# A change to a kernel

A Trainium2 kernel in raw Bass. Each change is traced through the code before it is run; then its result is given, and at the end why.

## The inputs

From the reference program:

~~~python
D_MODEL = 1024
BATCH = 1
SEQ = 256
DEPTH = 2
D_CONV = D_MODEL
CONV_GROUPS = 8
SHORT_CONV_K = 3
D_RNN = D_MODEL
RNN_HEADS = 4
RNN_HEAD_DIM = D_RNN // RNN_HEADS
RNN_CONV_K = 4
LRU_C = 8.0
N_BRANCH = 2
D_FF = 2816
D_IN = 3 * D_CONV + 2 * D_RNN + N_BRANCH * D_MODEL
SPLITS = (D_CONV, 2 * D_CONV, 3 * D_CONV, 3 * D_CONV + D_RNN, 3 * D_CONV + 2 * D_RNN)
ALPHA = (2.0 * DEPTH) ** 0.25
BETA = (8.0 * DEPTH) ** -0.25
LN_EPS = 1e-5
CTX_LEN = 256
GRID_W = 64
NORM_EPS = 1e-6
HY_WIDTH = 1024
HY_SHORT = 3
HY_EMB = 33
HY_BANDS = (HY_EMB - 1) // 2
HY_HIDDEN = 64
HY_TARGET = 1e-2
HY_SHORT_DECAY_PCT = 0.3
HY_LONG_DECAY_PCT = 1.5
ATT_HEADS = 8
ATT_KV_HEADS = 2
HEAD_DIM = 128
ATT_WIDTH = ATT_HEADS * HEAD_DIM
Q_BLOCK = 128
ROPE_THETA = 10000.0
EVEN_MIX = HY_WIDTH + ATT_WIDTH
EVEN_SPLITS = (3 * HY_WIDTH, HY_WIDTH, ATT_WIDTH, ATT_KV_HEADS * HEAD_DIM, ATT_KV_HEADS * HEAD_DIM, ATT_WIDTH)
EVEN_IN = sum(EVEN_SPLITS)
ML_HEADS = 8
ML_QK = 128
ML_V = 256
def setup_inputs(seed=0):
    out = dict(first_inputs(seed))
    for name, value in second_inputs(seed + 1).items():
        if name != "x":
            out[name + "_2"] = value
    return out
def setup_inputs(seed=0):
    import zlib
    import numpy as np
    out = dict(_drawn_inputs(seed))
    spreads = {}
    factors = {'b_merge': 4.488,
     'rc_b': 3.362,
     'rg_b': 8.0,
     'g_pre_2': 3.146,
     'g_post_2': 3.855,
     'e_conv_b_2': 5.447,
     'e_filt_freq_2': 8.0,
     'e_q_norm_2': 8.0,
     'e_k_norm_2': 8.0,
     'o_conv_b_2': 60.568,
     'o_head_norm_2': 23.979}
    for name, (base, spread) in spreads.items():
        noise = np.random.default_rng([zlib.crc32(name.encode()), seed]).standard_normal(out[name].shape)
        drawn = base * np.exp(spread * noise) if base else spread * noise
        out[name] = jnp.asarray(drawn.astype(out[name].dtype))
    for name, factor in factors.items():
        out[name] = (out[name] * factor).astype(out[name].dtype)
    return out
~~~

## The kernel

This version passes the check below. Parts that the changes do not touch are left out, as marked.

~~~python
from contextlib import ExitStack
import concourse.bass as bass
import numpy as np
from concourse import mybir
F32 = mybir.dt.float32
I32 = mybir.dt.int32
F32R = mybir.dt.float32r
ACT = mybir.ActivationFunctionType
ALU = mybir.AluOpType
P = 128
D = 1024
KT = D // P
SEQ = 256
RT = SEQ // P
# ... lines 15 to 18 left out
HEADS = 4
# ... lines 20 to 30 left out
SBUF_END = 229368
# ... lines 32 to 45 left out
GRID_W = 64
NORM_EPS = 1e-6
# ... lines 48 to 53 left out
MLC = 10
# ... lines 55 to 87 left out
def number_blocks():
    block, half, n, h = {}, {}, 0, 0
# ... lines 90 to 103 left out
def hi_slots():
    slot, before, after, last = {}, {}, {}, {}
# ... lines 106 to 117 left out
        last[s] = h
# ... lines 119 to 121 left out
def plan_layer(l):
    uses, count, pair = {}, [0] * 8, [0]
    last = l == DEPTH - 1
# ... lines 125 to 159 left out
    for h in range(HEADS):
# ... lines 161 to 163 left out
    for h in range(HEADS):
# ... lines 165 to 177 left out
    if last:
# ... lines 179 to 189 left out
def plan_banks():
    segments = {
        "start": (1, in_turn(*[("turn", b, b) for b in range(4)])),
        **{("layer", l): (1, plan_layer(l)) for l in range(DEPTH)},
        "even": (1, in_turn(
            *[("pre", k, k) for k in range(KT)], ("sp", 3, 0, 0), ("sp", 3, 1, 3),
# ... lines 196 to 211 left out
        "odd_y": (1, in_turn(*[("y", r, h, 4 * h + r) for r in range(RT) for h in range(2)])),
# ... lines 213 to 215 left out
    for name, (times, uses) in segments.items():
        per = [sum(b == bank for bank, _ in uses.values()) for b in range(8)]
        table[name] = {key: (bank, count[bank] + n, per[bank]) for key, (bank, n) in uses.items()}
        count = [c + times * p for c, p in zip(count, per)]
    return table
def build(nc, weights, mods, cols, lnrows, consts, cols2, hy_consts, filt, gate_w, ctx_rows, x, out):
    plan = plan_banks()
    n_blocks = weights.shape[0]
    with ExitStack() as ctx:
        def sb(name, shape, dt=F32):
            return ctx.enter_context(nc.sbuf_tensor(name, shape, dt))
        def sem(name):
            return ctx.enter_context(nc.semaphore(name))
        at = [ctx.enter_context(nc.sbuf_tensor("floor", [P, 8], F32)) and 16544]
# ... lines 230 to 238 left out
        xrow = place("xrow", [P, 4, D])
        at[0] += 4 * 2 * HALF
        w_hi = place("w_hi", [P, HI, HALF], F32R, xrow_at + 4 * RT * D)
        z_at, z = at[0], place("z", [P, RT, D])
        bcast_at, bcast = at[0], place("bcast", [P, 2, D])
# ... lines 244 to 260 left out
        rs = place("rs", [P, 56])
# ... lines 262 to 268 left out
        arena = place("arena", [P, (SBUF_END - arena_at) // 32 * 8])
# ... lines 270 to 273 left out
        gt_lo = place("gt_lo", [P, FT, SEQ], F32R, arena_at + 4 * FT * SEQ)
        top = [0]
        def part(n, *dims):
            view = arena[:, top[0]:top[0] + n]
            top[0] += n
            if len(dims) == 2:
# ... lines 280 to 285 stand in the diff
        ctmp = part(1024, 4, SEQ)
        ut_at, ut = arena_at + 4 * top[0], part(2048, KT, SEQ)
        xct_at, xct = arena_at + 4 * top[0], part(2048, KT, SEQ)
        th_i_at, th_i = arena_at + 4 * top[0], part(2048, KT, SEQ)
        th_r_at, th_r = arena_at + 4 * top[0], part(2048, KT, SEQ)
        a_t_at, a_t = arena_at + 4 * top[0], part(2048, KT, SEQ)
        gy_at, gy = arena_at + 4 * top[0], part(2048, KT, SEQ)
        mod_w = arena[:, top[0]:top[0] + BLK].rearrange("p (k n) -> p k n", k=KT)
        vacc = arena[:, top[0] + BLK:top[0] + BLK + 2048].rearrange("p (s c n) -> p s c n", s=2, c=2)
# ... lines 295 to 302 left out
        mt_hi = place("mt_hi", [P, KT, SEQ], F32R, th_r_at)
# ... lines 304 to 308 left out
        spec = part(4 * D, 4, D)
# ... lines 310 to 315 left out
        window = part(2 * D, 2, D)
        f_abs = window
        filt_sb = place("filt_sb", [P, FILTCOLS], F32, arena_at + 4 * top[0])
        f_mag = part(2 * D, 2, D)
        top[0] = FT * SEQ * 2
        sin_out, sin_in = ([part(SEQ)[0:HY_HIDDEN, :] for _ in range(2)] for _ in range(2))
        mod_at = (SBUF_END - arena_at) // 32 * 8 - 512
        mod_rows = arena[0:2, mod_at:mod_at + 512]
        f_sum = place("f_sum", [P, 2, D], F32, xt_at)
        f_dif = place("f_dif", [P, 2, D], F32, xt_at + 8 * D)
        erow = arena[:, second:second + 4 * D].rearrange("p (r n) -> p r n", r=4)
        dump = arena[:, second + 4 * D:second + 5 * D]
# ... lines 328 to 356 left out
        g_i, g_b, g_c, g_m, g_t, g_u = (part(ROWS) for _ in range(6))
        hi_parts = ((6, g_at), (4, bcast_at + 4 * D), (4, cv_at), (2, z_at + 4 * 3 * 512))
# ... lines 359 to 375 left out
        gw_hi = place("gw_hi", [P, KT, P], F32R, dec_at + 4 * KT * P)
        yrow = arena[:, top[0]:top[0] + 4 * D].rearrange("p (r n) -> p r n", r=4)
# ... lines 378 to 386 left out
        banks = ctx.enter_context(nc.psum_tensor("banks", [P, 8, 512], F32))
        yacc = banks[:, 4:8, :].rearrange("p (r h) n -> p r (h n)", r=RT)
        wt_in = [sem(f"wt_in{s}") for s in range(RING)]
        full = [sem(f"full{b}") for b in range(8)]
        free = [sem(f"free{b}") for b in range(8)]
        x_in = sem("x_in")
# ... lines 393 to 398 stand in the diff
        xc_done = sem("xc_done")
        gate_done = sem("gate_done")
        m2_done = sem("m2_done")
        root_done = sem("root_done")
        hg_done = sem("hg_done")
        x_hi_done = sem("x_hi_done")
        w_hi_done = sem("w_hi_done")
        w_lo_done = sem("w_lo_done")
        w_used = sem("w_used")
        m_done = sem("m_done")
        names = ("ctx_in", "hy_in", "gw_in", "cond_done", "unfolded", "mod_in", "vmod_in", "vmod_done", "ssq_done", "gain_done", "gcol_done",
                 "sin_in", "sin_out", "f_done", "abs_in", "abs_out", "conv_done", "copied", "th_done", "hg_in",
                 "prod_done", "mix_done", "sq_done", "root2", "kn_done", "k_done", "qg_done", "rope_done", "row_ok",
                 "p_done", "pn_done", "post_ss", "post_done", "gates_done", "rows_done", "qk_conv", "qk_th",
                 "qk_done", "dm_done", "dec_done", "pml_done", "den_in", "ml_th", "ml_ss_in", "ml_ss", "hn_done",
                 "ut_done", "gate_exp", "gate_ab", "gate_in", "gate_log", "gate_rows", "dec_zero", "ct_in", "em_in", "t_done", "even_free", "x2_hi", "x2_split", "mix_hi",
                 "mix_split", "root_x", "row_act", "row_dve", "gw_hi", "gw_split", "mt_hi", "mt_split")
        S2 = {name: sem(name) for name in names}
        sp_exp = sem("sp_exp")
        sp_abs = sem("sp_abs")
        out_done = sem("out_done")
        block = ctx.enter_context(nc.Block())
        def uses_before(i, key):
            if key[0] == "layer":
                bank, n, _ = plan["layer", i][key[1:]]
                return bank, n
            bank, n, per = plan[key[0]][key[1:]]
# ... lines 426 to 443 left out
        def spectrum_key(p):
            return (DEPTH - 1, "layer", "sp", p) if p < 3 else (0, "even", "sp", p)
# ... lines 446 to 472 left out
        def second_used(eng, h):
# ... lines 474 to 478 left out
            elif kind == "oy":
                filled(eng, 0, "odd_y", "y", RT - 1, rest[0] // 2)
# ... lines 481 to 490 left out
        def half_used(eng, h):
# ... lines 492 to 499 left out
            elif kind == "rg":
                filled(eng, l, "layer", "rg", HEADS - 1, side)
# ... lines 502 to 513 left out
        def _(sp):
            sp.dma_start(xrow[:, 0:RT, :], x.rearrange("o (r p) d -> p (o r) d", p=P)).then_inc(x_in, 16)
            sp.dma_start(cr[:, 0:P], consts[:, 0:P]).then_inc(id_in, 16)
            first = weights[0].rearrange("p (k n) -> p k n", k=KT)
            for side, arrived in ((0, w0_in), (1, wt_in[0])):
                sp.dma_start(ring[:, 0, :, side * SEQ:(side + 1) * SEQ], first[:, :, side * SEQ:(side + 1) * SEQ])\
                    .then_inc(arrived, 16)
            sp.dma_start(cr[:, P:CRCOLS], consts[:, P:CRCOLS]).then_inc(c_in, 16)
            sp.dma_start(c2[:], cols2).then_inc(c_in, 16)
            sp.dma_start(colsb[:], cols).then_inc(c_in, 16)
            for n in range(1, n_blocks):
                if n >= RING:
                    block_used(sp, n - RING)
                sp.dma_start(ring[:, n % RING], weights[n].rearrange("p (k n) -> p k n", k=KT)).then_inc(
                    wt_in[n % RING], 16)
                l, kind, *rest = block_keys[n]
                if l < DEPTH and (kind, *rest) in (("down", 0, 2), ("up", 1, 0), ("down", 1, 2)):
                    m = 3 * l + (("down", 0, 2), ("up", 1, 0), ("down", 1, 2)).index((kind, *rest))
                    if m >= 5:
                        continue
                    if m:
                        filled(sp, *mod_key("mrow", m - 1))
                    if kind == "up":
                        sp.wait_ge(m_done, 4 * l + 4)
                    else:
                        sp.wait_ge(S2["vmod_done"], FFN_ORDER.index(FFN_MODS[l, rest[0]][-1]) + 1)
                    sp.dma_start(mod_w, mods[m].rearrange("p (k n) -> p k n", k=KT)).then_inc(S2["mod_in"], 16)
            for r in range(RT):
                sp.wait_ge(S2["post_done"], 4 + r + 1)
                sp.dma_start(out[:, r * P:(r + 1) * P, :].rearrange("o p d -> p (o d)"), xrow[:, r, :])\
                    .then_inc(out_done, 16)
            sp.wait_ge(out_done, 16 * RT)
        @block.gpsimd
        def _(pool):
            nc.gpsimd.memset(cv_pad[:], 0.0).then_inc(ready, 1)
            nc.gpsimd.memset(xr_pad[:], 0.0).then_inc(ready, 1)
            for s in free:
                pool.sem_inc(s, 1)
            for l in range(DEPTH):
                for n in range(3):
                    if 3 * l + n:
# ... lines 555 to 557 left out
                    for i in range(2):
                        pool.dma_start(bcast[:, i, :], lnrows[l * 6 + 2 * n + i:l * 6 + 2 * n + i + 1, :]
                                       .to_broadcast([P, D])).then_inc(row_in, 16)
# ... lines 561 to 570 left out
                    if l == DEPTH - 1 and n == 2:
                        filled(pool, *mod_key("mrow", 4))
                        pool.dma_start(hyw[:], hy_consts[:, 0:HYW]).then_inc(S2["hy_in"], 16)
                        pool.dma_start(window[:].rearrange("p a b -> p (a b)"), hy_consts[:, HYW:HYW + 2 * D])\
# ... lines 575 to 577 left out
                        pool.dma_start(xrow[:, RT:2 * RT, :], ctx_rows.rearrange("o (r p) d -> p (o r) d", p=P))\
# ... lines 579 to 584 left out
        def _(pe):
# ... lines 586 to 594 left out
            def columns_half(l, x_h, x_l, *key, split=None):
                h = HALF_OF[(l,) + key]
                b = take(pe, l, "layer", *key)
                _, hi, lo = half_views(h)
# ... lines 599 to 627 left out
            def gates(l):
                his, los = zip(*(half_views(HALF_OF[l, "rg", side])[1:] for side in range(2)))
                for h in range(HEADS):
                    pe.wait_ge(xc_done, l * HEADS + h + 1)
# ... lines 632 to 645 left out
            def mod_row(m, ks):
# ... lines 647 to 657 left out
                b, _ = uses_before(key[0], key[1:])
# ... lines 659 to 668 left out
            def turn(l, n):
                m = 3 * l + n
                for r in range(RT):
                    mod_row(m, range(r * KT // 2, (r + 1) * KT // 2))
                    for k in range(KT):
# ... lines 674 to 679 left out
                        mm = nc.tensor.transpose(
                            banks[:, k // 2, (k % 2) * SEQ + r * P:(k % 2) * SEQ + (r + 1) * P],
                            xrow[:, r, k * P:(k + 1) * P], ident)
# ... lines 683 to 694 left out
            def rows(l, n, src_hi, src_lo, kind, *key, halves, depth, ready, between=None):
                def products(h, r, u, low):
                    _, hi, lo = half_views(h)
                    half, k = (u0[h] + u) // depth, (u0[h] + u) % depth
                    out = yacc[:, r, half * 512:(half + 1) * 512]
# ... lines 700 to 703 left out
                    if low and k == depth - 1:
                        mm.then_inc(full[4 + 2 * r + half], 1)
# ... lines 706 to 731 left out
            def take_rows(l, n):
                for r in range(RT):
                    for half in range(2):
                        take(pe, l, "layer", "y", n, r, half)
# ... lines 736 to 761 left out
                        released(pe, l, "layer", "up", f, k // 2, 1)
                rows(l, 2 * f, gt_hi, gt_lo, "down", f, halves=DOWN_HALVES, depth=FT, ready=product_ready,
                     between=filters if (l, f) == (DEPTH - 1, 1) else None)
            def group(out, pairs, done=None):
                for n, (lhs, rhs) in enumerate(pairs):
                    mm = nc.tensor.matmul(out, lhs, rhs, start=n == 0, stop=n == len(pairs) - 1)
# ... lines 768 to 773 stand in the diff
                pe.wait_ge(free[b], 1)
            for r in range(RT):
                for k in range(KT):
                    mm = nc.tensor.transpose(banks[:, k // 2, (k % 2) * SEQ + r * P:(k % 2) * SEQ + (r + 1) * P],
# ... lines 778 to 783 stand in the diff
                    pe.wait_ge(S2["cond_done"], 1)
                    pe.wait_ge(c_in, 48)
                turn(l, 0)
                for h in range(HEADS):
                    pair(l, x_hi, x_lo, "cv", h, split=None if h else l * 3 + 1)
                    if h == 0:
# ... lines 790 to 795 left out
                pe.wait_ge(S2["ut_done"], l * HEADS + HEADS)
# ... lines 797 to 805 left out
                rows(l, 1, mt_hi, mt_lo, "wo", halves=4, depth=KT, ready=merged_ready)
# ... lines 807 to 810 left out
            def tile_t(out, h, t, cols_n=ROWS, c0=0, ready=None):
                _, hi, lo = half_views(h)
                part_, cols_ = slice(t * P, (t + 1) * P), slice(c0, c0 + cols_n)
                hi_ready(h)
                for k in range(KT):
                    if ready is not None:
                        ready(k)
                    nc.tensor.matmul(out, hi[:, k, part_], x2_hi[:, k, cols_], start=k == 0, stop=False)
                    nc.tensor.matmul(out, hi[:, k, part_], x2_lo[:, k, cols_], start=False, stop=False)
                lo_ready(h)
                for k in range(KT):
                    mm = nc.tensor.matmul(out, lo[:, k, part_], x2_hi[:, k, cols_], start=False, stop=k == KT - 1)
                return mm
            def tile_r(out, h, r):
                _, hi, lo = half_views(h)
                rows_ = slice(r * P, (r + 1) * P)
# ... lines 827 to 834 left out
            def turn_all(src):
                for r in range(4):
                    pe.wait_ge(S2[("row_act", "row_dve")[r % 2]], r // 2 + 1)
# ... lines 838 to 843 left out
            def turn_segment(w):
                for r in range(2):
                    pe.wait_ge(S2[("row_act", "row_dve")[r]], 2 + w + 1)
                    for k in range(KT):
                        if r == 0 and k % 2 == 0:
                            take(pe, 0, "odd", "pre", w, k // 2)
                        b = plan["odd"]["pre", w, k // 2][0]
                        c0 = (k % 2) * SEQ + r * P
                        mm = nc.tensor.transpose(banks[:, b, c0:c0 + P], yrow[:, 2 * w + r, k * P:(k + 1) * P], ident)
# ... lines 853 to 963 left out
            def out_half(seg, kind, j, side, s_hi, s_lo, tiles, key, ready):
                h, half_k = j // 2, j % 2
                first, last = half_k == 0 and side == 0, half_k == 1 and side == 1
                n = HALF_OF[DEPTH, kind, j, side]
                _, hi, lo = half_views(n)
# ... lines 969 to 978 left out
                if last:
# ... lines 980 to 982 left out
                    for r in range(tiles):
# ... lines 984 to 986 left out
                        mm.then_inc(full[plan[seg]["y", *key(h, r)][0]], 1)
# ... lines 988 to 1000 left out
            def even_half(j, side):
                out_half("even_y", "ey", j, side, lambda k, rows_: mixt_hi[:, k, rows_],
                         lambda k, rows_: mixt_lo[:, k, rows_], 4, lambda h, r: (h, r),
                         lambda k: pe.wait_ge(S2["mix_split"], k + 1))
# ... lines 1005 to 1048 left out
            pe.wait_ge(S2["gw_split"], 1)
            def gate_columns(b, w):
                cols_ = slice(w * SEQ, (w + 1) * SEQ)
# ... lines 1052 to 1112 left out
            def odd_half(j, side):
                out_half("odd_y", "oy", j, side, lambda k, rows_: mt2_hi[k // 2][:, k % 2, rows_],
                         lambda k, rows_: mt2_lo[:, k, rows_], RT, lambda h, r: (r, h),
                         lambda k: pe.wait_ge(S2["mt_split"], k // 2 + 1))
            for i in range(ML_HEADS):
# ... lines 1118 to 1125 left out
                for half in range(2):
                    b = take(pe, i, "ml", "s", half)
                    for j in range(2):
                        kt = 2 * (1 - half) + j
# ... lines 1130 to 1165 left out
        def _(act):
# ... lines 1167 to 1174 left out
            def weights_hi(h):
# ... lines 1176 to 1183 left out
                raw, hi, _ = half_views(h)
# ... lines 1185 to 1225 left out
            nc.scalar.activation(small[:, 16:32], small[:, 0:16], ACT.Exp).then_inc(sp_exp, 1)
            for l in range(DEPTH):
                half_b, half_m, decay = half_bs[:, l, :], half_ms[:, l, :], decays[:, l, :]
# ... lines 1229 to 1233 left out
                for h in range(HEADS):
# ... lines 1235 to 1243 left out
                    if l * HEADS + h:
                        act.wait_ge(xc_done, l * HEADS + h)
# ... lines 1246 to 1248 left out
                def merge_gate(q, side):
                    b = filled(act, l, "layer", "yg", q, side)
                    k = 4 * (q % 2) + 2 * side
                    for j in range(2):
                        kk = 8 * (q // 2 - 1) + k + j
                        last = nc.scalar.activation(th_g[:, kk, :], banks[:, b, j * SEQ:(j + 1) * SEQ],
                                                    ACT.Tanh, scale=0.5, bias=half_m[:, kk:kk + 1])
                    last.then_inc(free[b], 1)
# ... lines 1257 to 1262 stand in the diff
                            after(l, "rg", gate)
                        b = filled(act, l, "layer", "rg", h, gate)
                        for j in range(2):
                            k = 2 * h + j
# ... lines 1267 to 1281 stand in the diff
                                     ACT.Sqrt, scale=-1.0).then_inc(root_done, 1)
                for q in range(2):
                    for side in range(2):
                        if q + side:
                            after(l, "yg", q, side)
                        b = filled(act, l, "layer", "yg", q, side)
# ... lines 1288 to 1309 left out
            def squared(r):
                copy(dump, xrow[:, r, :], S2["ssq_done"], ACT.Square, accum_out=rs[:, r:r + 1])
# ... lines 1312 to 1328 left out
            act.wait_ge(S2["root_x"], 1)
            copy(erow[:, 0, :], xrow[:, 0, :], S2["row_act"], scale=rs[:, 28:29])
            spectra(2)
            copy(erow[:, 2, :], xrow[:, 2, :], S2["row_act"], scale=rs[:, 30:31])
            act.wait_ge(S2["gain_done"], 1)
            for k in range(0, KT, 2):
# ... lines 1335 to 1337 left out
                for w in range(2):
                    x = A.activation(xt[:, k, w * SEQ:(w + 1) * SEQ], banks[:, b, w * SEQ:(w + 1) * SEQ],
                                     ACT.Identity, scale=gain[:, 0, k, w:w + 1], bias=mod[:, 0, k, w:w + 1])
# ... lines 1341 to 1347 left out
            def gain_copy(w, h):
                b = filled(act, 0, "even", "gg", w, h)
                copy(bcast[:, w, h * 512:(h + 1) * 512], banks[:, b, :], free[b])
            for i in range(KT):
# ... lines 1352 to 1366 left out
                copy(z512[:, 0, :], banks[:, b, :], S2["th_done"], ACT.Tanh, scale=0.5)
# ... lines 1368 to 1376 left out
            def query(h):
                b = filled(act, h, "heads", "q")
                copy(q_sb[:, h % 2, :], banks[:, b, :], None, ACT.Copy, scale=c2[:, C2["qk"]:C2["qk"] + 1])
# ... lines 1380 to 1390 left out
            for t in range(2):
                b = filled(act, 0, "kv", "kss", t)
                act.wait_ge(S2["row_ok"], t + 1)
                copy(banks[:, b, :], banks[:, b, :], S2["root2"], ACT.Sqrt, scale=1.0)
# ... lines 1395 to 1398 left out
            def weights_exp(h, rows_):
                for r in rows_:
                    act.wait_ge(S2["p_done"], 4 * h + r + 1)
                    b = plan["heads"]["s", r][0]
# ... lines 1403 to 1405 left out
                    copy(p_sb[:, r % 2, 0:n], banks[:, b, 0:n], free[b], ACT.Exp, scale=rs[:, 4 + r:5 + r],
                         bias=rs[:, 8 + r:9 + r], accum_out=rs[:, 12 + r:13 + r])
# ... lines 1408 to 1457 left out
            def row_squares(r):
                act.wait_ge(S2["post_done"], r + 1)
# ... lines 1460 to 1463 left out
            act.wait_ge(S2["root_x"], 2)
# ... lines 1465 to 1467 left out
            def segment(w):
                cols_ = slice(w * SEQ, (w + 1) * SEQ)
                for q in range(4):
                    if q % 2 == 0:
                        b = filled(act, 0, "odd", "pre", w, q)
                        for k in (2 * q, 2 * q + 1):
                            x = A.activation(xt[:, k, cols_], banks[:, b, (k % 2) * SEQ:(k % 2 + 1) * SEQ], ACT.Identity,
                                             scale=gain[:, 1, k, w:w + 1], bias=mod[:, 1, k, w:w + 1])
# ... lines 1476 to 1484 left out
            act.wait_ge(S2["root_x"], 3)
# ... lines 1486 to 1530 left out
            for i in range(ML_HEADS):
# ... lines 1532 to 1554 left out
                for d in range(2):
                    for r in range(2):
                        x = A.activation(dec[:, d, 2 + r, r * P:(r + 1) * P], dmask[:, d, r * P:(r + 1) * P], ACT.Exp,
                                         scale=-1.0, bias=ml_c[:, MLC + 4 * d + 2 + r:MLC + 4 * d + 3 + r])
# ... lines 1559 to 1582 left out
        def _(dve):
# ... lines 1584 to 1620 left out
            def filters(q):
# ... lines 1622 to 1625 left out
                elif q in (4, 5):
                    t = q - 4
                    for c in range(4):
                        b = filled(dve, DEPTH - 1, "layer", "f3", t, c)
                        cols_ = slice((c % 2) * 512, (c % 2 + 1) * 512)
# ... lines 1631 to 1657 left out
            def rsqrt(dst, var, tmp):
                v.tensor_scalar(dst.bitcast(I32), var.bitcast(I32), -0.5, float(0x5F3759DF), ALU.mult, ALU.add)
                for _ in range(3):
# ... lines 1661 to 1669 left out
            def row_sum(l, n, r, half, alpha):
                cols_ = slice(half * 512, (half + 1) * 512)
                b = filled(dve, l, "layer", "y", n, r, half)
                v.scalar_tensor_tensor(z[:, r, cols_], xrow[:, r, cols_], alpha, banks[:, b, :], ALU.mult, ALU.add)\
                    .then_inc(free[b], 1)
                v.drain()
                v.bn_stats(stats[:, r, half, :], z[:, r, cols_])
# ... lines 1677 to 1679 left out
            def norm(l, n, alpha, eps):
                for r in range(RT):
# ... lines 1682 to 1689 left out
                    v.tensor_scalar(y.bitcast(I32), var.bitcast(I32), -0.5, float(0x5F3759DF), ALU.mult, ALU.add)
                    for _ in range(3):
# ... lines 1692 to 1698 left out
                    halves = [slice(half * 512, (half + 1) * 512) for half in range(2)]
                    for cols_ in halves:
                        v.scalar_tensor_tensor(xrow[:, r, cols_], z[:, r, cols_], mv[:, r, 0:1], bcast[:, 0, cols_],
                                               ALU.subtract, ALU.mult)
                    v.drain()
                    for cols_ in halves:
                        x = v.scalar_tensor_tensor(xrow[:, r, cols_], xrow[:, r, cols_], y, bcast[:, 1, cols_],
# ... lines 1706 to 1757 left out
            def log1p(dst, y, tmp, tmp2):
# ... lines 1759 to 1767 left out
                for odd in (13.0, 11.0, 9.0, 7.0, 5.0, 3.0, 1.0):
                    v.drain()
                    v.tensor_tensor(dst, dst, tmp2, ALU.mult)
                    v.drain()
                    v.tensor_scalar(dst, dst, 2.0 / odd, None, ALU.add)
# ... lines 1773 to 1778 stand in the diff
            for h in range(HI):
                weights_lo(h)
            dve.wait_ge(c_in, 48)
            lcs = colsb[:].rearrange("p (l c) -> p l c", l=DEPTH)
            ap = lcs[:, :, LCOL["a_param"]:LCOL["a_param"] + 8]
# ... lines 1784 to 1795 left out
            for l in range(DEPTH):
# ... lines 1797 to 1804 left out
                for h in range(HEADS):
                    two = slice(2 * h, 2 * h + 2)
# ... lines 1807 to 1847 left out
                for h in range(HEADS):
                    if h == HEADS - 1:
                        for gate in range(2):
                            after(l, "rg", gate)
                    dve.wait_ge(gate_done, l * HEADS + h + 1)
                    two = slice(2 * h, 2 * h + 2)
                    v.tensor_tensor(ctmp[:, 0:2, :], a_t[:, two, :], a_t[:, two, :], ALU.mult)
                    v.scalar_tensor_tensor(th_i[:, two, :], th_i[:, two, :], 1.0, xct[:, two, :], ALU.add, ALU.mult)
                    v.drain()
                    v.scalar_tensor_tensor(th_r[:, two, :], ctmp[:, 0:2, :], 1.0, th_r[:, two, :], ALU.add,
# ... lines 1858 to 1861 left out
                v.memset(th_r[:, :, 0:1], 1.0)
                v.drain()
                v.scalar_tensor_tensor(th_i[:].rearrange("p a b -> p (a b)"), th_i[:].rearrange("p a b -> p (a b)"),
                                       0.5, th_r[:].rearrange("p a b -> p (a b)"), ALU.mult, ALU.mult)
                v.drain()
                after(l, "yg", 0, 1)
                for k in range(KT):
                    v.tensor_tensor_scan(th_r[:, k, :], a_t[:, k, :], th_i[:, k, :], 0.0, ALU.mult, ALU.add)
# ... lines 1870 to 1875 left out
                v.tensor_tensor(a_t[:].rearrange("p a b -> p (a b)"), th_r[:].rearrange("p a b -> p (a b)"),
                                gy[:].rearrange("p a b -> p (a b)"), ALU.mult)
                split(hg_hi[:], hg_lo[:], a_t[:]).then_inc(hg_done, 1)
# ... lines 1879 to 1890 left out
                for q in range(2):
                    for side in range(2):
                        b = filled(dve, l, "layer", "or", q, side)
                        k = 4 * q + 2 * side
                        two = slice(k, k + 2)
# ... lines 1896 to 1901 left out
                        split(mt_hi[:, two, :], mt_lo[:, two, :], mt[:, two, :]).then_inc(m_done, 1)
# ... lines 1903 to 1928 left out
            v.reciprocal(rs[:, 32:40], banks[:, b, 0:8]).then_inc(free[b], 1)
# ... lines 1930 to 1935 left out
            v.drain().then_inc(S2["root_x"], 1)
            for r in (1, 3):
                v.tensor_scalar(erow[:, r, :], xrow[:, r, :], rs[:, 28 + r:29 + r], None, ALU.mult)\
                    .then_inc(S2["row_dve"], 1)
# ... lines 1940 to 2073 left out
            def mix_split(*tiles):
                for k in tiles:
                    dve.wait_ge(S2["mix_hi"], k + 1)
                    v.tensor_tensor(mixt_lo[:, k, :], mixt[:, k, :], mixt_hi[:, k, :].bitcast(F32), ALU.subtract)\
                        .then_inc(S2["mix_split"], 1)
# ... lines 2079 to 2126 left out
            def gained(seg, h, tiles, key, layer):
                for r in range(tiles):
                    b = plan[seg]["y", *key(h, r)][0]
                    dve.wait_ge(S2["post_ss"], 8 * layer + h * tiles + r + 1)
                    v.tensor_tensor(yrow[:, r, h * 512:(h + 1) * 512], banks[:, b, :],
                                    bcast[:, r // RT, h * 512:(h + 1) * 512], ALU.mult)
            def post(seg, tiles, key, layer):
                for p in range(tiles // 2):
                    for r in (2 * p, 2 * p + 1):
                        b = plan[seg]["y", *key(1, r)][0]
                        dve.wait_ge(S2["post_ss"], 8 * layer + tiles + r + 1)
                        v.tensor_tensor(yrow[:, r, 512:1024], banks[:, b, :], bcast[:, r // RT, 512:1024], ALU.mult)
                    ss = rs[:, 16 + 4 * p:20 + 4 * p].rearrange("p (r h) -> p r h", h=2)
                    mean, y = rs[:, 24:26], rs[:, 4:6]
                    v.tensor_tensor(mean, ss[:, :, 0], ss[:, :, 1], ALU.add)
                    v.drain()
                    for r in (2 * p, 2 * p + 1):
                        for h in range(2):
                            dve.sem_inc(free[plan[seg]["y", *key(h, r)][0]], 1)
                    v.tensor_scalar(mean, mean, 1.0 / D, 4 * NORM_EPS, ALU.mult, ALU.add)
                    if p:
                        dve.wait_ge(S2["ssq_done"], 6)
                        v.tensor_scalar(rs[:, 26:28], rs[:, 0:2], 1.0 / D, NORM_EPS, ALU.mult, ALU.add)
                        v.drain()
                        root(rs[:, 4:8], rs[:, 24:28], rs[:, 12:16], rs[:, 8:12])
                        v.drain().then_inc(S2["root_x"], 1)
                        v.tensor_scalar(yrow[:, 1, :], xrow[:, 1, :], rs[:, 7:8], None, ALU.mult)\
                            .then_inc(S2["row_dve"], 1)
                    else:
                        v.drain()
                        root(y, mean, rs[:, 12:14], rs[:, 14:16])
                    for j in range(2):
                        r = 2 * p + j
                        v.scalar_tensor_tensor(xrow[:, r, :], yrow[:, r, :], y[:, j:j + 1], xrow[:, r, :], ALU.mult,
                                               ALU.add).then_inc(S2["post_done"], 1)
            for j in range(3):
                for side in range(0 if j else 1, 2):
                    after(DEPTH, "ey", j, side)
                if j == 1:
                    dve.wait_ge(S2["gw_hi"], 1)
                    v.tensor_tensor(gw_lo[:], gw[:], gw_hi[:].bitcast(F32), ALU.subtract).then_inc(S2["gw_split"], 1)
# ... lines 2168 to 2170 left out
            def segment(w):
                cols_ = slice(w * SEQ, (w + 1) * SEQ)
# ... lines 2173 to 2197 left out
            v.drain().then_inc(S2["root_x"], 1)
            v.tensor_scalar(yrow[:, 3, :], xrow[:, 3, :], rs[:, 31:32], None, ALU.mult).then_inc(S2["row_dve"], 1)
# ... lines 2200 to 2260 left out
            def mt_split(i):
                dve.wait_ge(S2["mt_hi"], i + 1)
                tiles = slice(2 * i, 2 * i + 2)
                v.tensor_tensor(mt2_lo[:, tiles, :], mt2[:, tiles, :], mt2_hi[i].bitcast(F32), ALU.subtract)\
                    .then_inc(S2["mt_split"], 1)
            for i in range(ML_HEADS):
# ... lines 2267 to 2293 left out
                b = plan["ml"]["z",][0]
# ... lines 2295 to 2304 left out
                bs = [filled(dve, i, "ml", "s", half) for half in range(2)]
                for d in range(2):
                    dve.wait_ge(S2["dec_done"], i * 2 + d + 1)
                    for half in range(2):
                        x = v.scalar_tensor_tensor(p_ml[:, d, 2 * half:2 * half + 2, :].rearrange("p k t -> p (k t)"),
                                                   banks[:, bs[half], :], 0.25 * HD ** -0.5,
                                                   dec[:, d, 2 * half:2 * half + 2, :].rearrange("p k t -> p (k t)"),
# ... lines 2312 to 2314 left out
                for bb in (plan["ml"]["mb",][0], *bs):
# ... lines 2316 to 2318 left out
                if i:
                    mt_split(i - 1)
# ... lines 2321 to 2327 left out
                for r in range(RT):
                    b = plan["ml"]["n", 0, r][0]
# ... lines 2330 to 2332 left out
                for r in range(RT):
                    b = plan["ml"]["n", 1, r][0]
# ... lines 2335 to 2340 left out
                v.tensor_scalar(den[:, 20:22], den[:, 16:18], 1.0 / ML_V, 4 * NORM_EPS, ALU.mult, ALU.add)
# ... lines 2342 to 2357 left out
                dve.sem_inc(free[b], 1)
            after(DEPTH, "oy", 0, 1)
            mt_split(ML_HEADS - 1)
            for j in (1, 2):
                for side in range(2):
                    after(DEPTH, "oy", j, side)
                if j == 1:
                    gained("odd_y", 0, RT, lambda h, r: (r, h), 1)
            post("odd_y", RT, lambda h, r: (r, h), 1)
def weight_blocks(i):
    def block(m):
        k, n = m.shape
        assert (k, n) == (D, 512), (k, n)
        return m.reshape(KT, P, n).transpose(1, 0, 2).reshape(P, BLK)
    def units(m):
        k = m.shape[0] // P
        u = [m[j * P:(j + 1) * P, h * 512:(h + 1) * 512] for h in range(2) for j in range(k)]
# ... lines 2375 to 2377 left out
    for l in range(DEPTH):
# ... lines 2379 to 2386 left out
        for h in range(HEADS):
            for a, b in ((1, 2), (3, 0)):
                out.append(block(np.concatenate([w[:, a * D + 256 * h:a * D + 256 * h + 256],
                                                 w[:, b * D + 256 * h:b * D + 256 * h + 256]], 1)))
        merged = [block(w[:, 4 * D + 512 * q:4 * D + 512 * (q + 1)]) for q in range(6)]
        out.append(merged[2])
        out.append(np.concatenate([i["rg_w"][l, g].reshape(HEADS * 2, P, 256).transpose(1, 0, 2).reshape(P, 2048)
# ... lines 2394 to 2404 left out
def second_blocks(i):
# ... lines 2406 to 2416 left out
    q0 = 4 * D
    out += [block(*[w[:, p * D + c * P:p * D + (c + 1) * P] for p in (1, 2, 0, 3)]) for c in range(KT)]
    out.append(block(w[:, q0 + D:q0 + D + 512]))
    g0 = q0 + D + 512
# ... lines 2421 to 2423 left out
    for h in range(ML_HEADS):
        wide = [w[:, a + 256 * h:a + 256 * (h + 1)] for a in (2 * D, 4 * D, 6 * D)]
        out.append(block(w[:, P * h:P * (h + 1)], w[:, D + P * h:D + P * (h + 1)], wide[0]))
# ... lines 2427 to 2429 left out
def second_columns(i):
# ... lines 2431 to 2435 left out
    hy = [[i["e_conv_w_2"][0][j, p * D + c * P:p * D + (c + 1) * P] for p in range(3) for j in range(3)]
          + [i["e_conv_b_2"][0][p * D + c * P:p * D + (c + 1) * P] for p in range(3)]
# ... lines 2438 to 2441 left out
    for h in range(ML_HEADS):
        for base in (0, D):
            s = slice(base + P * h, base + P * (h + 1))
# ... lines 2445 to 2453 left out
def gate_weights(i):
    w = np.zeros((D, 2, 64), np.float32)
    for g in range(4):
        c0 = 32 * (g // 2)
        w[:, g % 2, c0:c0 + ML_HEADS] = i["o_w_in_2"][0][:, 8 * D + ML_HEADS * g:8 * D + ML_HEADS * (g + 1)]
# ... lines 2459 to 2473 left out
def resident_constants():
# ... lines 2475 to 2485 left out
    rows_, cols_ = (pos // GRID_W).astype(f32), (pos % GRID_W).astype(f32)
    ang = np.concatenate([np.tile(inv[:, None] * p_[None, :], (2, 1)) for p_ in (rows_, cols_)], 0).astype(f32)
    return np.concatenate([np.eye(P), np.ones((P, P)), turn, *masks, np.cos(ang), np.sin(ang)], 1).astype(f32)
def hyena_constants():
# ... lines 2490 to 2496 left out
    deltas = np.linspace(np.log(HY_TARGET) / HY_LONG_DECAY, np.log(HY_TARGET) / HY_SHORT_DECAY, D, dtype=np.float32)
# ... lines 2498 to 2528 left out
~~~

## The check

Each version is built for the chip and then run in the instruction-level simulator with its race detector on. The run must end, and the outputs must be finite and agree with the reference within bounds. A version can fail by a data race, a semaphore race, a deadlock, NaN or inf, wrong values, a read of memory that it has not written, or a refusal by the build. The simulator fills memory that was never written with NaN and refuses most reads of bytes that still belong to an earlier tile.

## Change 1, to the kernel above

~~~diff
--- before.py
+++ after.py
@@ -280,6 +280,7 @@
                 view = view.rearrange("p (a b) -> p a b", a=dims[0])
             return view
         top[0] = 2 * FT * SEQ
+        warm = arena[:, 0:512]
         sg = part(1024, 2, 512)
         top[0] = 0
         c_sb = part(512, 2, SEQ)
@@ -393,6 +394,7 @@
         c_in = sem("c_in")
         id_in = sem("id_in")
         w0_in = sem("w0_in")
+        warm_in = sem("warm_in")
         ready = sem("ready")
         row_in = sem("row_in")
         norm_done = sem("norm_done")
@@ -768,6 +770,12 @@
                 if done is not None:
                     mm.then_inc(full[done], 1)
                 return mm
+            def keep_busy(times):
+                for _ in range(times):
+                    nc.tensor.matmul(banks[:, 4, :], warm[:, 0:P], warm[:], start=True, stop=True)
+            pe.wait_ge(warm_in, 1)
+            pe.wait_ge(free[4], 1)
+            keep_busy(3)
             pe.wait_ge(id_in, 16)
             pe.wait_ge(x_in, 16)
             for b in range(4):
@@ -778,6 +786,7 @@
                                              xrow[:, r, k * P:(k + 1) * P], ident)
                     if r == RT - 1 and k % 2:
                         mm.then_inc(full[k // 2], 1)
+            keep_busy(3)
             for l in range(DEPTH):
                 ffn(l, 0)
                 if l == 0:
@@ -1257,6 +1266,15 @@
                 for side in range(2):
                     after(l, "yg", 2, side)
                     merge_gate(2, side)
+                def decay_powers(h):
+                    for k in (2 * h, 2 * h + 1):
+                        nc.scalar.activation(a_t[:, k, :], th_r[:, k, :], ACT.Exp,
+                                             scale=decay[:, k:k + 1], bias=decay[:, k:k + 1])
+                    nc.scalar.drain()
+                    for k in (2 * h, 2 * h + 1):
+                        last = nc.scalar.activation(th_r[:, k, :], th_r[:, k, :], ACT.Tanh,
+                                                    scale=decay[:, k:k + 1], bias=decay[:, k:k + 1])
+                    last.then_inc(gate_done, 1)
                 for h in range(HEADS):
                     for gate, th in ((0, th_i), (1, th_r)):
                         if h == HEADS - 1:
@@ -1267,15 +1285,10 @@
                             last = nc.scalar.activation(th[:, k, :], banks[:, b, j * SEQ:(j + 1) * SEQ], ACT.Tanh,
                                                         scale=0.5, bias=half_b[:, 8 * gate + k:8 * gate + k + 1])
                         last.then_inc(free[b], 1)
-                    nc.scalar.drain()
-                    for k in (2 * h, 2 * h + 1):
-                        nc.scalar.activation(a_t[:, k, :], th_r[:, k, :], ACT.Exp,
-                                             scale=decay[:, k:k + 1], bias=decay[:, k:k + 1])
-                    nc.scalar.drain()
-                    for k in (2 * h, 2 * h + 1):
-                        last = nc.scalar.activation(th_r[:, k, :], th_r[:, k, :], ACT.Tanh,
-                                                    scale=decay[:, k:k + 1], bias=decay[:, k:k + 1])
-                    last.then_inc(gate_done, 1)
+                    if h:
+                        decay_powers(h - 1)
+                nc.scalar.drain()
+                decay_powers(HEADS - 1)
                 after(l, "yg", 0, 0)
                 act.wait_ge(m2_done, l * HEADS + HEADS)
                 nc.scalar.activation(th_r[:].rearrange("p a b -> p (a b)"), th_r[:].rearrange("p a b -> p (a b)"),
@@ -1773,6 +1786,7 @@
                 v.drain()
                 v.tensor_tensor(dst, dst, tmp, ALU.mult)
                 v.drain()
+            v.memset(warm[:], 1.0).then_inc(warm_in, 1)
             dve.wait_ge(x_in, 16)
             features_lo(None, None, 0)
             dve.wait_ge(ready, 2)
~~~

### Trace

1. Hunks in order.
 - `warm = arena[:, 0:512]`: an F32 view over the columns that `c_sb` also takes.
 - `warm_in`: a new semaphore.
 - PE: `keep_busy`, waits on `warm_in` and `free[4]`, three matmuls into bank 4 before the opening transposes and three after.
 - ACT: `decay_powers(h)` holds the Exp, drain and Tanh of one head.
 - ACT: the loop runs `decay_powers(h - 1)` inside trip h, without the former drain before Exp. The last head follows a drain after the loop.
 - DVE: `v.memset(warm[:], 1.0).then_inc(warm_in, 1)` before its first wait.

2. Are the new operands legal? `warm[:, 0:P]` is [128,128] fp32, `warm[:]` is [128,512] fp32, and the output `banks[:, 4, :]` is 512 fp32, exactly one 2 KiB bank. The memset fills all 512 columns that both operands read, and `pe.wait_ge(warm_in, 1)` orders it. No read of unwritten bytes. No storage is added, since `warm` is a view.

3. Can the first PE waits hang? DVE issues the memset before `dve.wait_ge(x_in, 16)`, with only definitions printed ahead of it. Pool performs two memsets and then `for s in free: pool.sem_inc(s, 1)`. Neither waits on PE. `free[4]` reaches 1 and PE passes. The wait does not consume the value, so the first planned `take` of bank 4 still sees its count. `warm_in` has one increment and one waiter, so no second increment can meet it.

4. Does bank 4 collide? The start segment names only `("turn", b, b) for b in range(4)`. Any reader of bank 4 waits on `full[4]`, directly or through another engine's wait, and `keep_busy` never increments it. The first increment comes from a later PE instruction, and the Trainium skill's TensorE page says matmuls start and complete in program order. All six warm-up matmuls are therefore finished by then. Each has `start=True`, and the sum they leave is 128.0, a value nobody reads. A real group's own start overwrites it. The `full` and `free` counts are unchanged.

5. Can `warm` be overwritten while the second `keep_busy(3)` reads it? Columns 0:512 lie under the FFN product (`gt_lo` starts at column FT * SEQ, `sg` at 2 * FT * SEQ) and under `c_sb`. With D_FF = 2816, FT is 22, so the product covers 0:11264. A product is written only after an "up" bank is full, and those PE matmuls follow `keep_busy` in queue order. `c_sb` comes after the FFN. `mod_w` begins at 512 + 1024 + 6 * 2048 = 13824, away from `warm`. The printed DVE start uses `colsb` columns, and the printed ACT start uses `small`. Temporaries in lines 1784 to 1795 are not shown. No printed writer races.

6. ACT loop by hand.
 - h = 0: Tanh to `th_i[0]`, `th_i[1]`, `th_r[0]`, `th_r[1]`. `if h` is false.
 - h = 1: four Tanh into tiles 2 and 3, then `decay_powers(0)`: Exp reads `th_r[0]`, `th_r[1]` into `a_t`, drain, Tanh in place, `gate_done` 1.
 - h = 2: tiles 4 and 5, then `decay_powers(1)`, `gate_done` 2.
 - h = 3: tiles 6 and 7, then `decay_powers(2)`, `gate_done` 3. Then drain and `decay_powers(3)`, `gate_done` 4.
 Each layer gives 4, matching DVE's `l * HEADS + h + 1`. Every tile receives the same arithmetic once.

7. Is the Exp's read of `th_r` ordered after its write? For heads 1 and 2 the inner drain of the preceding `decay_powers` lies between. For head 3 the explicit drain does. For head 0 no drain lies between. The write of `th_r[1]` is followed by four activations, each pair behind a wait on `full` of a head-1 bank, before the first Exp. The skill's VectorE page reports a stale read between consecutive operations, on ScalarE's accumulator too, and that one intervening DVE operation removes it. Four lie here, on an engine the skill calls strict FIFO. If head 1 reuses head 0's gate banks, the chain free, PE, full also orders it by semaphore. The bank choice in `plan_layer` is left out. This remains the open risk: a detector that counts only drains and semaphores could report it.

8. Does `gate_done` still cover `th_i` and `a_t`? For head 0, its `th_i` writes and Exp outputs precede the inner drain, and the increment is on the Tanh after it. For the others the same holds. DVE then edits tiles 2h and 2h+1 while ACT writes only later tiles. The in-place Tanh follows the Exp reads through the drain. No overlap.

9. Can the postponement deadlock? DVE now receives `gate_done` 3 only after ACT passes `after(l, "rg", 0)`, `after(l, "rg", 1)` and the rg banks of head 3. DVE's own `after(l, "rg", gate)` comes only at h = 3, after it has waited for `gate_done` 3 at h = 2. So ACT's conversions must not need DVE's low halves from those same calls. `half_used` for rg waits on PE's `filled(... HEADS - 1, side)`. PE needs `xc_done`, given in DVE's earlier loop, and rg banks released by ACT's Tanh. The low halves PE uses there were made by earlier calls. A ring reload depends on a block RING back. Bodies of `weights_hi`, `after` and part of `gates` are left out, but the printed lines form no cycle.

10. After the loop, `act.wait_ge(m2_done, l * HEADS + HEADS)` needs all four `gate_done`, and all are issued before it. `after(l, "yg", 0, 0)` keeps its place.

11. Weighing: the warm-up is fully ordered by `warm_in`, `free[4]` and PE order. The riskiest access is head 0's Exp on `th_r[0]` and `th_r[1]` without a drain. Four later activations and their bank waits separate it from the write, though no printed line proves a semaphore chain. The forecast is a pass, with a data race as the main alternative and a hang far behind.

Verdict before the run: it passes the check (chance of passing: 62 in 100).

### Result

The version failed with a data race.

~~~text
RaceCondition: Single-core race (core 0)
READ(arena_74) without proper synchronization with prior op WRITE(arena_74) which is Activation instruction #91, but this READ is only synchronized with Activation instructions through #88.
Prior Instruction I-16235 : ACT Activation wait:S[full1]>=13 out=[dt.float32@arena_74_set+7680:[[21216, 128], [1, 256]]] in=[dt.float32@banks_set+512:[[4096, 128], [1, 256]], dt.float32@half_bs_56_set+8:[[32, 128], [1, 1]], 0.5, 0] func=ActivationFunctionType.Tanh 
Current Instruction I-16243 : ACT Activation out=[dt.float32@arena_74_set+9728:[[21216, 128], [1, 256]]] in=[dt.float32@arena_74_set+7680:[[21216, 128], [1, 256]], dt.float32@decays_58_set:[[16, 128], [1, 1]], dt.float32@decays_58_set:[[16, 128], [1, 1]], 0] func=ActivationFunctionType.Exp 
~~~

## Why change 1 failed

Another version passed the same check. Against the failing version (the hunks that bear on the fault; 3 others are left out):

~~~diff
--- before.py
+++ after.py
@@ -1285,9 +1287,9 @@
                             last = nc.scalar.activation(th[:, k, :], banks[:, b, j * SEQ:(j + 1) * SEQ], ACT.Tanh,
                                                         scale=0.5, bias=half_b[:, 8 * gate + k:8 * gate + k + 1])
                         last.then_inc(free[b], 1)
+                    nc.scalar.drain()
                     if h:
                         decay_powers(h - 1)
-                nc.scalar.drain()
                 decay_powers(HEADS - 1)
                 after(l, "yg", 0, 0)
                 act.wait_ge(m2_done, l * HEADS + HEADS)
~~~

`decay_powers(h)` starts with the Exp that reads `th_r[:, k, :]`. Change 1 removed the `nc.scalar.drain()` that stood in every trip between the gate Tanh and that Exp.

The message names the pair. `half_bs_56_set+8` is `8 * gate + k` with gate 1, k 0. `decays_58_set` at offset 0 is layer 0, k 0. Input +7680 is `th_r` tile 0 (512 + 1024 + 3 * 2048), and output +9728 is `a_t` tile 0, 2048 further.

So I-16235 is head 0's Tanh in trip 0, and I-16243 is its Exp in trip 1. Between them stand `th_r[1]` and head 1's four Tanh, without a drain. By the message, the Exp is ordered only through #88, which is before the write, #91, so head 1's `full` waits do not cover that write.

The deciding rule comes from the message: issue order between two ScalarE activations, even with instructions between, is not accepted as ordering. The repair puts `nc.scalar.drain()` before `if h:` in each trip, which orders write and read and cures the fault. The drain after the loop becomes unnecessary.

Chip: unclear, not run. The VectorE page measured stale reads between consecutive operations, one on ScalarE's accumulator, and found that one intervening DVE operation removes the DVE case. It gives no such measurement for plain ScalarE tiles with five activations between.

The trace in hindsight. Step 7 reached the exact access: "For head 0 no drain lies between". It then leaned on distance, "Four lie here, on an engine the skill calls strict FIFO". Strict FIFO is an issue order, and the measured benefit of one intervening instruction is stated for DVE, as an observation rather than a guarantee. The step applied it to ScalarE and to a checker that follows drains and semaphores.

Its other support, "If head 1 reuses head 0's gate banks", was conditional and false: synchronization reached only #88. Step 11 repeated that "no printed line proves a semaphore chain" and still forecast a pass.

The removed `nc.scalar.drain()` in each trip was what protected the same Tanh and Exp in the passing kernel. The diff shows that the drain inside `decay_powers` is the former second one and comes after the Exp, so for head 0 it comes too late. The findings for heads 1, 2 and 3, and the `gate_done` count of four, stand. The trace found no second fault.

To carry over. When a ScalarE stage is delayed by one loop trip and its leading drain removed, list for the first trip every drain or semaphore between the tile's write and its read; intervening activations do not count as ordering for this checker.
